# MLP hidden activations: the ScalarE/VectorE steps that form relu squared and split it into high and low float32r parts

A Trainium2 kernel in raw Bass, reviewed for correctness before it was run.

## The reference

~~~python
import math
import jax, jax.numpy as jnp
from jax import lax
import numpy as np
D_MODEL = 1024
BATCH = 1
SEQ = 1024
DEPTH = 2
DEC_BATCH = 8
DEC_SEQ = 4
PAST_LEN = 2048
PAGE_SIZE = 128
N_A_LAYERS = DEPTH // 2
N_B_LAYERS = DEPTH - N_A_LAYERS
SSM_GROUP = 16
SSM_GROUPS = D_MODEL // SSM_GROUP
SSM_STATE = 64
DT_MIN = 1e-3
DT_MAX = 1e-1
HEAD_DIM = 64
HEADS_PER_BRANCH = D_MODEL // HEAD_DIM
KV_HEADS_PER_BRANCH = 4
Q_PER_KV = HEADS_PER_BRANCH // KV_HEADS_PER_BRANCH
BRANCHES = ((128, 1), (512, 4), (2048, 16))
N_BRANCH = len(BRANCHES)
Q_WIDTH = N_BRANCH * HEADS_PER_BRANCH * HEAD_DIM
KV_WIDTH = N_BRANCH * 2 * KV_HEADS_PER_BRANCH * HEAD_DIM
ATTN_OUT = HEADS_PER_BRANCH * HEAD_DIM
D_FF = 4 * D_MODEL
ROPE_THETA = 10000.0
NORM_EPS = 1e-6
MAX_Q_BLOCK = 128
kernel_name = "yoco_s5_dilated_swa_decode_step"
def rmsnorm(x, g):
    xf = x.astype(jnp.float32)
    y = xf * lax.rsqrt(jnp.mean(xf * xf, axis=-1, keepdims=True) + NORM_EPS)
    return (y * g.astype(jnp.float32)).astype(x.dtype)
def rope(x, pos):
    half = HEAD_DIM // 2
    inv = ROPE_THETA ** (-jnp.arange(half, dtype=jnp.float32) / half)
    ang = pos[:, None] * inv[None, :]
    shp = (ang.shape[0],) + (1,) * (x.ndim - 3) + (half,)
    cos = jnp.cos(ang).reshape(shp)
    sin = jnp.sin(ang).reshape(shp)
    xf = x.astype(jnp.float32)
    x1, x2 = xf[..., :half], xf[..., half:]
    return jnp.concatenate([x1 * cos - x2 * sin, x2 * cos + x1 * sin], axis=-1).astype(x.dtype)
def s5_mixer(u, h0_re, h0_im, a_re, a_im, log_dt, b_re, b_im, c_re, c_im, d_skip, w_glu):
    f32 = jnp.float32
    n, t, _ = u.shape
    uf = u.astype(f32)
    ug = uf.reshape(n, t, SSM_GROUPS, SSM_GROUP)
    dt = jnp.exp(log_dt.astype(f32))[:, None]
    ar, ai = a_re.astype(f32), a_im.astype(f32)
    mag = jnp.exp(ar * dt)
    lr, li = mag * jnp.cos(ai * dt), mag * jnp.sin(ai * dt)
    den = ar * ar + ai * ai
    nr, ni = lr - 1.0, li
    zr = (nr * ar + ni * ai) / den
    zi = (ni * ar - nr * ai) / den
    br, bi = b_re.astype(f32), b_im.astype(f32)
    bbr = zr[..., None] * br - zi[..., None] * bi
    bbi = zr[..., None] * bi + zi[..., None] * br
    xr = jnp.einsum('ntgc,gpc->ntgp', ug, bbr)
    xi = jnp.einsum('ntgc,gpc->ntgp', ug, bbi)
    if h0_re is not None:
        h0r, h0i = h0_re.astype(f32), h0_im.astype(f32)
        xr = xr.at[:, 0].add(lr * h0r - li * h0i)
        xi = xi.at[:, 0].add(lr * h0i + li * h0r)
    a_r = jnp.broadcast_to(lr, xr.shape)
    a_i = jnp.broadcast_to(li, xr.shape)
    def combine(e1, e2):
        a1r, a1i, b1r, b1i = e1
        a2r, a2i, b2r, b2i = e2
        return (a2r * a1r - a2i * a1i, a2r * a1i + a2i * a1r,
                a2r * b1r - a2i * b1i + b2r, a2r * b1i + a2i * b1r + b2i)
    _, _, hr, hi = lax.associative_scan(combine, (a_r, a_i, xr, xi), axis=1)
    y = (jnp.einsum('ntgp,gcp->ntgc', hr, c_re.astype(f32))
         - jnp.einsum('ntgp,gcp->ntgc', hi, c_im.astype(f32)))
    y = y.reshape(n, t, D_MODEL) + d_skip.astype(f32) * uf
    y = jax.nn.gelu(y).astype(u.dtype)
    z = y @ w_glu
    out = z[..., :D_MODEL] * jax.nn.sigmoid(z[..., D_MODEL:])
    return out, hr[:, -1], hi[:, -1]
def sqrelu_mlp(x, w_up, w_down):
    return jnp.square(jax.nn.relu(x @ w_up)) @ w_down
def shared_kv(h, pos, kv_norm, w_kv):
    n, t, _ = h.shape
    kv = (rmsnorm(h, kv_norm) @ w_kv).reshape(n, t, N_BRANCH, 2, KV_HEADS_PER_BRANCH, HEAD_DIM)
    k = rope(kv[:, :, :, 0], pos)
    kvs = jnp.stack([k, kv[:, :, :, 1]], axis=3)
    return [kvs[:, :, g] for g in range(N_BRANCH)]
def dilated_prompt(q, kv, window, dil):
    b, s = q.shape[:2]
    m = window // dil
    L = s // dil
    bq = math.gcd(L, MAX_Q_BLOCK)
    nb = L // bq
    kw = bq + m
    qs = q.reshape(b, L, dil, KV_HEADS_PER_BRANCH, Q_PER_KV, HEAD_DIM).transpose(0, 2, 1, 3, 4, 5)
    qs = qs.reshape(b, dil, nb, bq, KV_HEADS_PER_BRANCH, Q_PER_KV, HEAD_DIM)
    kvs = kv.reshape(b, L, dil, 2, KV_HEADS_PER_BRANCH, HEAD_DIM).transpose(0, 2, 1, 3, 4, 5)
    kvs = jnp.pad(kvs, ((0, 0), (0, 0), (m, 0), (0, 0), (0, 0), (0, 0)))
    kidx = (jnp.arange(nb) * bq)[:, None] + jnp.arange(kw)[None, :]
    kb = kvs[:, :, kidx]
    qpos = (jnp.arange(nb) * bq)[:, None] + jnp.arange(bq)[None, :]
    kpos = kidx - m
    dist = qpos[:, :, None] - kpos[:, None, :]
    mask = (dist >= 0) & (dist <= m) & (kpos[:, None, :] >= 0)
    sc = jnp.einsum('bwnqgre,bwnjge->bwngrqj', qs, kb[:, :, :, :, 0],
                    preferred_element_type=jnp.float32) * (HEAD_DIM ** -0.5)
    sc = jnp.where(mask[None, None, :, None, None], sc, -jnp.inf)
    lse = jax.nn.logsumexp(sc, axis=-1)
    p = jnp.exp(sc - lse[..., None])
    o = jnp.einsum('bwngrqj,bwnjge->bwnqgre', p.astype(kv.dtype), kb[:, :, :, :, 1],
                   preferred_element_type=jnp.float32)
    o = o.reshape(b, dil, L, KV_HEADS_PER_BRANCH, Q_PER_KV, HEAD_DIM).transpose(0, 2, 1, 3, 4, 5)
    o = o.reshape(b, s, HEADS_PER_BRANCH, HEAD_DIM)
    lse = lse.transpose(0, 1, 2, 5, 3, 4).reshape(b, dil, L, KV_HEADS_PER_BRANCH, Q_PER_KV)
    lse = lse.transpose(0, 2, 1, 3, 4).reshape(b, s, HEADS_PER_BRANCH)
    return o, lse
def dilated_sample(q, kv_new, kv_past, window, dil):
    n, t = q.shape[:2]
    wp = kv_past.shape[1]
    m = window // dil
    kv_all = jnp.concatenate([kv_past.astype(kv_new.dtype), kv_new], axis=1)
    idx = wp + jnp.arange(t)[:, None] - dil * jnp.arange(m + 1)[None, :]
    valid = idx >= 0
    kg = kv_all[:, jnp.clip(idx, 0, None)]
    qh = q.reshape(n, t, KV_HEADS_PER_BRANCH, Q_PER_KV, HEAD_DIM)
    sc = jnp.einsum('ntgre,ntjge->ntgrj', qh, kg[:, :, :, 0],
                    preferred_element_type=jnp.float32) * (HEAD_DIM ** -0.5)
    sc = jnp.where(valid[None, :, None, None, :], sc, -jnp.inf)
    lse = jax.nn.logsumexp(sc, axis=-1)
    p = jnp.exp(sc - lse[..., None])
    o = jnp.einsum('ntgrj,ntjge->ntgre', p.astype(kv_new.dtype), kg[:, :, :, 1],
                   preferred_element_type=jnp.float32)
    return o.reshape(n, t, HEADS_PER_BRANCH, HEAD_DIM), lse.reshape(n, t, HEADS_PER_BRANCH)
def dilated_mixer(h, pos, kv_branches, kv_past, w_q, w_o):
    n, t, _ = h.shape
    q = rope((h @ w_q).reshape(n, t, N_BRANCH, HEADS_PER_BRANCH, HEAD_DIM), pos)
    outs, lses = [], []
    for g, (win, dil) in enumerate(BRANCHES):
        if kv_past is None:
            o, l = dilated_prompt(q[:, :, g], kv_branches[g], win, dil)
        else:
            o, l = dilated_sample(q[:, :, g], kv_branches[g], kv_past[g], win, dil)
        outs.append(o)
        lses.append(l)
    wts = jax.nn.softmax(jnp.stack(lses, axis=0), axis=0)
    o = jnp.einsum('gnth,gnthe->nthe', wts, jnp.stack(outs, axis=0))
    return o.reshape(n, t, ATTN_OUT).astype(h.dtype) @ w_o
def run_trunk(x, pos, h0_re, h0_im, kv_past, norm_mix, norm_ffn, ssm_a_re, ssm_a_im, ssm_log_dt,
              ssm_b_re, ssm_b_im, ssm_c_re, ssm_c_im, ssm_d, w_glu, kv_norm, w_kv, w_q, w_o,
              w_up, w_down, final_norm):
    h = x
    fin_re, fin_im = [], []
    kv = None
    for i in range(DEPTH):
        hn = rmsnorm(h, norm_mix[i])
        if i < N_A_LAYERS:
            a = i
            mix, hr, hi = s5_mixer(hn, None if h0_re is None else h0_re[a],
                                   None if h0_im is None else h0_im[a],
                                   ssm_a_re[a], ssm_a_im[a], ssm_log_dt[a], ssm_b_re[a], ssm_b_im[a],
                                   ssm_c_re[a], ssm_c_im[a], ssm_d[a], w_glu[a])
            fin_re.append(hr)
            fin_im.append(hi)
        else:
            if kv is None:
                kv = shared_kv(h, pos, kv_norm, w_kv)
            j = i - N_A_LAYERS
            mix = dilated_mixer(hn, pos, kv, kv_past, w_q[j], w_o[j])
        h = h + mix
        h = h + sqrelu_mlp(rmsnorm(h, norm_ffn[i]), w_up[i], w_down[i])
    return rmsnorm(h, final_norm), kv, jnp.stack(fin_re, axis=0), jnp.stack(fin_im, axis=0)
def setup_inputs(seed: int = 0) -> dict:
    key = jax.random.key(seed)
    ks = iter(jax.random.split(key, 40))
    f32 = jnp.float32
    def nrm(shape, scale):
        return jax.random.normal(next(ks), shape, f32) * scale
    kvb = lambda w: (DEC_BATCH, min(w, PAST_LEN), 2, KV_HEADS_PER_BRANCH, HEAD_DIM)
    sshape = (N_A_LAYERS, DEC_BATCH, SSM_GROUPS, SSM_STATE)
    return {
        "x_prompt": nrm((BATCH, SEQ, D_MODEL), 1.0),
        "x_sample": nrm((DEC_BATCH, DEC_SEQ, D_MODEL), 1.0),
        "cache_kv_w128": nrm(kvb(BRANCHES[0][0]), 1.0),
        "cache_kv_w512": nrm(kvb(BRANCHES[1][0]), 1.0),
        "cache_kv_w2048": nrm(kvb(BRANCHES[2][0]), 1.0),
        "state_ssm_re": nrm(sshape, 0.1),
        "state_ssm_im": nrm(sshape, 0.1),
        "norm_mix": 1.0 + nrm((DEPTH, D_MODEL), 0.01),
        "norm_ffn": 1.0 + nrm((DEPTH, D_MODEL), 0.01),
        "ssm_a_re": -0.5 + nrm((N_A_LAYERS, SSM_GROUPS, SSM_STATE), 0.01),
        "ssm_a_im": math.pi * jnp.arange(SSM_STATE, dtype=f32) + nrm((N_A_LAYERS, SSM_GROUPS, SSM_STATE), 0.01),
        "ssm_log_dt": jax.random.uniform(next(ks), (N_A_LAYERS, SSM_GROUPS), f32,
                                         math.log(DT_MIN), math.log(DT_MAX)),
        "ssm_b_re": nrm((N_A_LAYERS, SSM_GROUPS, SSM_STATE, SSM_GROUP), (2 * SSM_GROUP) ** -0.5),
        "ssm_b_im": nrm((N_A_LAYERS, SSM_GROUPS, SSM_STATE, SSM_GROUP), (2 * SSM_GROUP) ** -0.5),
        "ssm_c_re": nrm((N_A_LAYERS, SSM_GROUPS, SSM_GROUP, SSM_STATE), SSM_STATE ** -0.5),
        "ssm_c_im": nrm((N_A_LAYERS, SSM_GROUPS, SSM_GROUP, SSM_STATE), SSM_STATE ** -0.5),
        "ssm_d": nrm((N_A_LAYERS, D_MODEL), 1.0),
        "w_glu": nrm((N_A_LAYERS, D_MODEL, 2 * D_MODEL), D_MODEL ** -0.5),
        "kv_norm": 1.0 + nrm((D_MODEL,), 0.01),
        "w_kv": nrm((D_MODEL, KV_WIDTH), D_MODEL ** -0.5),
        "w_q": nrm((N_B_LAYERS, D_MODEL, Q_WIDTH), D_MODEL ** -0.5),
        "w_o": nrm((N_B_LAYERS, ATTN_OUT, D_MODEL), ATTN_OUT ** -0.5),
        "w_up": nrm((DEPTH, D_MODEL, D_FF), D_MODEL ** -0.5),
        "w_down": nrm((DEPTH, D_FF, D_MODEL), D_FF ** -0.5),
        "final_norm": 1.0 + nrm((D_MODEL,), 0.01),
    }
def reference(x_prompt, x_sample, cache_kv_w128, cache_kv_w512, cache_kv_w2048, state_ssm_re, state_ssm_im,
              norm_mix, norm_ffn, ssm_a_re, ssm_a_im, ssm_log_dt, ssm_b_re, ssm_b_im, ssm_c_re, ssm_c_im,
              ssm_d, w_glu, kv_norm, w_kv, w_q, w_o, w_up, w_down, final_norm):
    seq = x_prompt.shape[1]
    dec_seq = x_sample.shape[1]
    pos_p = jnp.arange(seq, dtype=jnp.float32)
    pos_s = PAST_LEN + jnp.arange(dec_seq, dtype=jnp.float32)
    y_prompt, kv_p, re_p, im_p = run_trunk(
        x_prompt, pos_p, None, None, None, norm_mix, norm_ffn, ssm_a_re, ssm_a_im, ssm_log_dt,
        ssm_b_re, ssm_b_im, ssm_c_re, ssm_c_im, ssm_d, w_glu, kv_norm, w_kv, w_q, w_o, w_up, w_down, final_norm)
    y_sample, kv_s, re_s, im_s = run_trunk(
        x_sample, pos_s, state_ssm_re, state_ssm_im, (cache_kv_w128, cache_kv_w512, cache_kv_w2048),
        norm_mix, norm_ffn, ssm_a_re, ssm_a_im, ssm_log_dt, ssm_b_re, ssm_b_im, ssm_c_re, ssm_c_im,
        ssm_d, w_glu, kv_norm, w_kv, w_q, w_o, w_up, w_down, final_norm)
    w0 = min(BRANCHES[0][0], seq)
    w1 = min(BRANCHES[1][0], seq)
    w2 = min(BRANCHES[2][0], seq)
    return (y_prompt, y_sample,
            kv_p[0][:, seq - w0:], kv_p[1][:, seq - w1:], kv_p[2][:, seq - w2:],
            kv_s[0], kv_s[1], kv_s[2],
            re_p, im_p, re_s, im_s)
_drawn_inputs = setup_inputs
def setup_inputs(seed=0):
    import zlib
    import numpy as np
    out = dict(_drawn_inputs(seed))
    spreads = {}
    factors = {'norm_mix': 5.684,
     'norm_ffn': 13.428,
     'ssm_a_re': 66.859,
     'kv_norm': 118.329,
     'final_norm': 189.446,
     'cache_kv_w128': 19.499,
     'cache_kv_w512': 22.314,
     'cache_kv_w2048': 27.212}
    for name, (base, spread) in spreads.items():
        noise = np.random.default_rng([zlib.crc32(name.encode()), seed]).standard_normal(out[name].shape)
        drawn = base * np.exp(spread * noise) if base else spread * noise
        out[name] = __import__('jax').numpy.asarray(drawn.astype(out[name].dtype))
    for name, factor in factors.items():
        out[name] = (out[name] * factor).astype(out[name].dtype)
    return out
~~~

## The kernel before

This version passed the check below.

Parts that the change does not touch are left out, as marked.

~~~python
import concourse.bass as bass
from concourse import mybir
from contextlib import ExitStack
F32 = mybir.dt.float32
F32R = mybir.dt.float32r
ACT = mybir.ActivationFunctionType
ALU = mybir.AluOpType
AX = mybir.AxisListType
D = 1024
SEQ = 1024
NS, TS = 8, 4
NSMP = NS * TS
NT = SEQ + NSMP
KT = D // 128
TG, TW = 3, NT // 3
G, PST, GC = 64, 64, 16
NQ = G // 2
L = 8
NCH = SEQ // L
FF = 4 * D
HD = 64
NKV = 4
EPS = 1e-6
BR = ((128, 1), (512, 4), (2048, 16))
NTT = SEQ // 128
NEG = -1.0e30
H_AT = 0
RS_AT = H_AT + KT * NT * 4
TMP_AT = RS_AT + NT * 4
SMALL_AT = TMP_AT + 2 * NT * 4
XH_AT = SMALL_AT + 4096
XL_AT = XH_AT + KT * NT * 4
HIDH_AT = XL_AT + KT * NT * 4
HIDL_AT = HIDH_AT + 4 * NT * 4
RAW_AT = HIDL_AT + 4 * NT * 4
WH_AT = RAW_AT + 2 * 8192
WL_AT = WH_AT + 2 * 8192
TOP_AT = WL_AT + 2 * 8192
class Signals:
    def __init__(self, m, phase):
        self.m, self.phase = m, phase
    def __call__(self, name):
        sem = self.m.nc.alloc_semaphore(name=f"{self.phase}_{name}")
        self.m.used.append(sem)
        return sem
class Chain:
    def __init__(self, eng, sem, n=0):
        self.eng, self.sem, self.n = eng, sem, n
    def __call__(self, ins):
        self.n += 1
        ins.then_inc(self.sem, 1)
        self.eng.wait_ge(self.sem, self.n)
def peeled(eng, n, body):
    body(0)
    with eng.Fori(1, n - 1) as i:
        body(i)
    body(n - 1)
class Mem:
    def __init__(self, nc, ctx):
        self.nc, self.used, self.base = nc, [], (nc.sbuf_base + 31) // 32 * 32
        self.norm_signals, self.norms = None, 0
        self.ps = ctx.enter_context(nc.psum_tensor("PS", [128, 8, 512], F32))
        self.h = self.at("H", [128, KT, NT], F32, H_AT)
        self.rs = self.at("RS", [128, NT], F32, RS_AT)
        self.tmp = self.at("TMP", [128, 2, NT], F32, TMP_AT)
        self.ident = self.at("IDENT", [128, 128], F32, SMALL_AT)
        self.ones = self.at("ONES", [128, 128], F32R, SMALL_AT + 512)
        self.gain = self.at("GAIN", [128, 7, KT], F32, SMALL_AT + 1024)
        self.eps = self.at("EPS", [128, 1], F32, SMALL_AT + 1280)
        self.xh = self.at("XH", [128, KT, NT], F32R, XH_AT)
        self.xl = self.at("XL", [128, KT, NT], F32R, XL_AT)
        self.hidh = self.at("HIDH", [128, 4, NT], F32R, HIDH_AT)
        self.hidl = self.at("HIDL", [128, 4, NT], F32R, HIDL_AT)
        self.raw = self.at("RAW", [128, 2, 2048], F32, RAW_AT)
        self.wh = self.at("WH", [128, 2, 2048], F32R, WH_AT)
        self.wl = self.at("WL", [128, 2, 2048], F32R, WL_AT)
    def clear_signals(self):
        self.nc.clear_and_free_semaphores(self.used)
        self.nc.all_engine_barrier()
        self.used = []
    def at(self, name, shape, dt, offset):
        return self.nc.alloc_sbuf_tensor_at(name, shape, dt, offset=self.base + offset)
    def dram(self, name, shape):
        return self.nc.dram_tensor(name, shape, F32).ap()
class Ahead:
    def __init__(self, nc, m, sig, loads):
        self.nc, self.m, self.loads = nc, m, loads
        self.w_in, self.w_hi, self.w_lo = [sig("w_in0"), sig("w_in1")], sig("w_hi"), sig("w_lo")
        self.per_slot = 16 * len([s for s, _, _ in loads if s == 0])
    def load(self, sp, slot=None):
        for at, dst, src in self.loads:
            if slot is None or at == slot:
                sp.dma_start(dst, src).then_inc(self.w_in[at], 16)
    def hi(self, act, slot=None):
        for s in range(2) if slot is None else (slot,):
            act.wait_ge(self.w_in[s], self.per_slot)
            self.nc.scalar.activation(self.m.wh[:, s, :], self.m.raw[:, s, :], ACT.Copy).then_inc(self.w_hi, 1)
    def lo(self, dve, slot=None):
        for s in range(2) if slot is None else (slot,):
            dve.wait_ge(self.w_hi, s + 1)
            self.nc.vector.tensor_tensor(self.m.wl[:, s, :], self.m.raw[:, s, :], f32(self.m.wh[:, s, :]),
                                         ALU.subtract).then_inc(self.w_lo, 1)
G_MIX0, G_MIX1, G_FFN0, G_FFN1, G_KV, G_FIN, G_SKIP = range(7)
def f32(ap):
    return ap.bitcast(F32)
class Norm:
    def __init__(self, nc, m, gain, at, frees=0, sums=0):
        if m.norm_signals is None:
            sig = Signals(m, "nm")
            m.norm_signals = [sig(n) for n in ("x_free", "x_hi", "x_lo", "squared", "gathered", "parts", "summed", "mean", "final")]
        self.x_free, self.x_hi, self.x_lo, self.squared, self.gathered, self.parts, self.summed, self.mean, self.final = m.norm_signals
        self.nc, self.m, self.gain, self.n = nc, m, gain, m.norms
        m.norms += 1
        self.at8, self.at7, self.at2, self.frees, self.sums = KT * self.n, (KT - 1) * self.n, 2 * self.n, frees, sums
        self.sq = m.at(f"SQ{self.n}", [128, 2, NT], F32, at)
        self.sqr = m.at(f"SQR{self.n}", [128, 2, NT], F32R, at)
    def hi(self, act, k):
        scale = 1.0 if self.gain is None else self.m.gain[:, self.gain, k:k + 1]
        self.nc.scalar.activation(self.m.xh[:, k, :], self.m.h[:, k, :], ACT.Copy, scale=scale).then_inc(self.x_hi, 1)
    def lo(self, dve, k):
        m = self.m
        dve.wait_ge(self.x_hi, self.at8 + k + 1)
        if self.gain is None:
            ins = self.nc.vector.tensor_tensor(m.xl[:, k, :], m.h[:, k, :], f32(m.xh[:, k, :]), ALU.subtract)
        else:
            ins = self.nc.vector.scalar_tensor_tensor(out=m.xl[:, k, :], in0=m.h[:, k, :], scalar=m.gain[:, self.gain, k:k + 1],
                                                      in1=f32(m.xh[:, k, :]), op0=ALU.mult, op1=ALU.subtract)
        ins.then_inc(self.x_lo, 1)
    def ready(self, pe, k):
        pe.wait_ge(self.x_lo, self.at8 + k + 1)
    def square(self, act, k):
        if k >= 2:
            act.wait_ge(self.gathered, self.at7 + k - 1)
        self.nc.scalar.activation(self.sq[:, 0 if k else 1, :], self.m.h[:, k, :], ACT.Square).then_inc(self.squared, 1)
    def gather(self, dve, k):
        if k == 0:
            return
        dve.wait_ge(self.squared, self.at8 + k + 1)
        if k >= 2:
            dve.wait_ge(self.gathered, self.at7 + k - 1)
        self.nc.vector.tensor_tensor(self.sq[:, 1, :], self.sq[:, 1, :], self.sq[:, 0, :], ALU.add).then_inc(self.gathered, 1)
    def split_sum(self, dve):
        dve.wait_ge(self.gathered, self.at7 + KT - 1)
        self.nc.vector.tensor_copy(self.sqr[:, 0, :], self.sq[:, 1, :]).then_inc(self.parts, 1)
        dve.wait_ge(self.parts, self.at2 + 1)
        self.nc.vector.tensor_tensor(self.sqr[:, 1, :], self.sq[:, 1, :], f32(self.sqr[:, 0, :]), ALU.subtract).then_inc(self.parts, 1)
    def sum_up(self, pe, outs):
        pe.wait_ge(self.parts, self.at2 + 2)
        for out, lo in outs:
            n = out.shape[1]
            for part in range(2):
                mm = self.nc.tensor.matmul(out, self.m.ones[:], self.sqr[:, part, lo:lo + n], start=(part == 0), stop=(part == 1))
        mm.then_inc(self.summed, 1)
def product(nc, m, bank, wh, wl, xh, xl, kn, sem, ready=None, freed=None, ts=range(TG)):
    for k in range(kn):
        if ready:
            ready(k)
        for t in ts:
            c = slice(t * TW, (t + 1) * TW)
            out = m.ps[:, bank + t, 0:TW]
            nc.tensor.matmul(out, wh(k), xh[:, k, c], start=(k == 0), stop=False)
            nc.tensor.matmul(out, wh(k), xl[:, k, c], start=False, stop=False)
        for t in ts:
            c = slice(t * TW, (t + 1) * TW)
            mm = nc.tensor.matmul(m.ps[:, bank + t, 0:TW], wl(k), xh[:, k, c], start=False, stop=(k == kn - 1))
        if freed is not None and k < kn - 1:
            mm.then_inc(freed, 1)
    if sem is not None:
        mm.then_inc(sem, 1)
def banks(m, s):
    return m.ps[:, 3 * s:3 * s + 3, 0:TW]
def cols3(ap):
    return ap.rearrange("p (t c) -> p t c", t=TG)
def mlp_ahead(nc, m, phase, w_up):
    up_v = w_up.rearrange("(k p) n -> p k n", p=128)
    return Ahead(nc, m, Signals(m, phase), [(j, m.raw[:, j, :].rearrange("p (k n) -> p k n", k=KT),
                                             up_v[:, :, 256 * j:256 * j + 256]) for j in range(2)])
def mlp_phase(nc, m, block, phase, ahead, norm, free, w_up, w_down, tail):
    NC_ = FF // 512
    up_v = w_up.rearrange("(k p) n -> p k n", p=128)
    down_v = w_down.rearrange("(k p) n -> p k n", p=128)
    sig = Signals(m, phase)
    w_in, w_hi, w_lo, done = ahead.w_in, ahead.w_hi, ahead.w_lo, sig("done")
    relu, sq, hid_hi, hid_lo, added = sig("relu"), sig("sq"), sig("hid_hi"), sig("hid_lo"), sig("added")
    lifted, inverse = sig("lifted"), sig("inverse")
    USED = (2, 4, 8, 12)
    tail.done, tail.added, tail.w_lo, tail.inverse = done, added, w_lo, inverse
    def load(sp, c, j):
        raw = m.raw[:, j % 2, :]
        if j < 2:
            src = up_v[:, :, bass.ds(c * 512 + 256 * j, 256)]
            dst = raw.rearrange("p (k n) -> p k n", k=KT)
        else:
            src = down_v[:, bass.ds(c * 4, 4), 512 * (j - 2):512 * (j - 1)]
            dst = raw.rearrange("p (k n) -> p k n", k=4)
        sp.dma_start(dst, src).then_inc(w_in[j % 2], 16)
    def is_last(c):
        return isinstance(c, int) and c == NC_ - 1
    @block.sync
    def _(sp):
        def body(c):
            for j in range(4):
                if is_last(c) and j >= 2:
                    continue
                sp.wait_ge(w_lo, 4 * c + j + 1)
                load(sp, c + (j + 2) // 4, (j + 2) % 4)
        peeled(sp, NC_, body)
        tail.load(sp)
    @block.scalar
    def _(act):
        def split_hi(c, j):
            act.wait_ge(w_in[j % 2], 16 * (2 * c + j // 2) + 16)
            nc.scalar.activation(m.wh[:, j % 2, :], m.raw[:, j % 2, :], ACT.Copy).then_inc(w_hi, 1)
        def body(c):
            for j in range(4):
                if j < 2:
                    for i in (2 * j, 2 * j + 1):
                        act.wait_ge(done, 12 * c + i + 1)
                        if i or not isinstance(c, int) or c:
                            act.wait_ge(sq, 4 * c + i)
                        nc.scalar.activation(cols3(m.tmp[:, 0, :]), banks(m, i % 2), ACT.Relu).then_inc(relu, 1)
                        act.wait_ge(sq, 4 * c + i + 1)
                        nc.scalar.activation(m.hidh[:, i, :], m.tmp[:, 1, :], ACT.Copy).then_inc(hid_hi, 1)
                if is_last(c) and j >= 2:
                    for f in range(4 * (j - 2), 4 * (j - 1)):
                        tail.act(act, f)
                    continue
                act.wait_ge(done, 12 * c + USED[j])
                split_hi(c + (j + 2) // 4, (j + 2) % 4)
        peeled(act, NC_, body)
    @block.vector
    def _(dve):
        def split_lo(c, j):
            dve.wait_ge(w_hi, 4 * c + j + 1)
            nc.vector.tensor_tensor(m.wl[:, j % 2, :], m.raw[:, j % 2, :], f32(m.wh[:, j % 2, :]),
                                    ALU.subtract).then_inc(w_lo, 1)
        def mean(part):
            dve.wait_ge(norm.summed, norm.sums + part + 1)
            if part == 0:
                ins = nc.vector.tensor_scalar(m.rs[:, 0:SEQ].rearrange("p (b n) -> p b n", b=2), m.ps[:, 6:8, :], 1.0 / D, EPS,
                                              ALU.mult, ALU.add)
            else:
                ins = nc.vector.tensor_scalar(m.rs[:, SEQ:NT], m.ps[:, 6, 0:NSMP], 1.0 / D, EPS, ALU.mult, ALU.add)
            ins.then_inc(norm.mean, 1)
        norm.split_sum(dve)
        def body(c):
            first = isinstance(c, int) and c == 0
            for j in range(4):
                if j < 2:
                    for i in (2 * j, 2 * j + 1):
                        dve.wait_ge(relu, 4 * c + i + 1)
                        if i or not first:
                            dve.wait_ge(hid_lo, 4 * c + i)
                        nc.vector.tensor_tensor(m.tmp[:, 1, :], m.tmp[:, 0, :], m.tmp[:, 0, :],
                                                ALU.mult).then_inc(sq, 1)
                        dve.wait_ge(hid_hi, 4 * c + i + 1)
                        nc.vector.tensor_tensor(m.hidl[:, i, :], m.tmp[:, 1, :], f32(m.hidh[:, i, :]),
                                                ALU.subtract).then_inc(hid_lo, 1)
                        if first and i in (1, 2):
                            mean(i - 1)
                else:
                    for i in range(4):
                        f = 4 * (j - 2) + i
                        if first:
                            dve.wait_ge(norm.mean, norm.sums + 2)
                            nc.vector.tensor_tensor(m.h[:, f, :], m.h[:, f, :], m.rs[:], ALU.mult).then_inc(lifted, 1)
                        dve.wait_ge(done, 12 * c + 4 + f + 1)
                        if first:
                            dve.wait_ge(lifted, f + 1)
                        else:
                            dve.wait_ge(added, 8 * c - 7 + f)
                        hv = cols3(m.h[:, f, :])
                        nc.vector.tensor_tensor(hv, banks(m, f % 2), hv, ALU.add).then_inc(added, 1)
                        if is_last(c):
                            tail.dve(dve, f)
                if is_last(c) and j >= 2:
                    continue
                split_lo(c + (j + 2) // 4, (j + 2) % 4)
            if first:
                nc.vector.reciprocal(m.rs[:], m.rs[:]).then_inc(inverse, 1)
        peeled(dve, NC_, body)
    @block.tensor
    def _(pe):
        def body(c):
            first = isinstance(c, int) and c == 0
            for j in range(4):
                pe.wait_ge(w_lo, 4 * c + j + 1)
                wh, wl = m.wh[:, j % 2, :], m.wl[:, j % 2, :]
                if j < 2:
                    for i in (2 * j, 2 * j + 1):
                        if i >= 2:
                            pe.wait_ge(relu, 4 * c + i - 1)
                        elif first:
                            pe.wait_ge(*free[i])
                        else:
                            pe.wait_ge(added, 8 * c - 1 + i)
                        o = 128 * (i % 2)
                        product(nc, m, 3 * (i % 2), lambda k: wh[:, 256 * k + o:256 * k + o + 128],
                                lambda k: wl[:, 256 * k + o:256 * k + o + 128], m.xh, m.xl, KT, done,
                                (lambda k: norm.ready(pe, k)) if first and i == 0 else None)
                        if first and i == 1:
                            norm.sum_up(pe, [(m.ps[:, 6, :], 0), (m.ps[:, 7, :], 512)])
                        if first and i == 2:
                            pe.wait_ge(norm.mean, norm.sums + 1)
                            norm.sum_up(pe, [(m.ps[:, 6, 0:NSMP], SEQ)])
                else:
                    for i in range(4):
                        f = 4 * (j - 2) + i
                        if f < 2:
                            pe.wait_ge(relu, 4 * c + 3 + f)
                        else:
                            pe.wait_ge(added, 8 * c + f - 1)
                        o = 128 * i
                        for k in range(4):
                            if f == 0:
                                pe.wait_ge(hid_lo, 4 * c + k + 1)
                            for t in range(TG):
                                q = slice(t * TW, (t + 1) * TW)
                                w = wh[:, 512 * k + o:512 * k + o + 128]
                                out = m.ps[:, 3 * (f % 2) + t, 0:TW]
                                nc.tensor.matmul(out, w, m.hidh[:, k, q], start=(k == 0), stop=False)
                                nc.tensor.matmul(out, w, m.hidl[:, k, q], start=False, stop=False)
                            for t in range(TG):
                                q = slice(t * TW, (t + 1) * TW)
                                mm = nc.tensor.matmul(m.ps[:, 3 * (f % 2) + t, 0:TW],
                                                      wl[:, 512 * k + o:512 * k + o + 128],
                                                      m.hidh[:, k, q], start=False, stop=(k == 3))
                        mm.then_inc(done, 1)
        peeled(pe, NC_, body)
def mix_blocks(w, b, gated):
    wv = w.rearrange("(k p) n -> p k n", p=128)
    if gated:
        return [(0, wv[:, :, bass.ds(b * 128 + D, 128)]), (128, wv[:, :, bass.ds(b * 128, 128)])]
    return [(0, wv[:, :, bass.ds(b * 256, 256)])]
def mix_ahead(nc, m, phase, w, gated):
    sig = Signals(m, phase)
    raw = lambda s: m.raw[:, s, :].rearrange("p (k n) -> p k n", k=KT)
    loads = [(s, raw(s)[:, :, c:c + v.shape[2]], v) for s in range(2) for c, v in mix_blocks(w, s, gated)]
    return Ahead(nc, m, sig, loads)
def mix_product_phase(nc, m, block, phase, w, gated, ahead, norm, w_next, before=None, ready=None):
    NB = KT if gated else KT // 2
    sig = Signals(m, phase)
    w_in, w_hi, w_lo = ahead.w_in, ahead.w_hi, ahead.w_lo
    done, added = sig("done"), sig("added")
    if gated:
        gate, gated_out = sig("gate"), sig("gated_out")
    per_load = 32 if gated else 16
    x_ops = (m.xl, m.xh) if before else (m.xh, m.xl)
    def load(sp, b, s):
        dst = m.raw[:, s, :].rearrange("p (k n) -> p k n", k=KT)
        for c, v in mix_blocks(w, b, gated):
            sp.dma_start(dst[:, :, c:c + v.shape[2]], v).then_inc(w_in[s], 16)
    def last(c):
        return isinstance(c, int) and c == NB // 2 - 1
    def loop(eng, body):
        if NB // 2 > 2:
            peeled(eng, NB // 2, body)
        else:
            body(0)
            body(1)
    @block.sync
    def _(sp):
        def body(c):
            for s in range(2):
                sp.wait_ge(w_lo, 2 * c + s + 1)
                if last(c):
                    w_next.load(sp, s)
                else:
                    load(sp, 2 * c + s + 2, s)
        loop(sp, body)
    @block.scalar
    def _(act):
        def split_hi(b2, s):
            act.wait_ge(w_in[s], per_load * b2 + per_load)
            nc.scalar.activation(m.wh[:, s, :], m.raw[:, s, :], ACT.Copy).then_inc(w_hi, 1)
        def body(c):
            for s in range(2):
                if gated:
                    act.wait_ge(done, 4 * c + 2 * s + 1)
                    if s or not isinstance(c, int) or c:
                        act.wait_ge(gated_out, 2 * c + s)
                    nc.scalar.activation(cols3(m.tmp[:, 0, :]), banks(m, 0), ACT.Sigmoid).then_inc(gate, 1)
                if last(c) and s:
                    for k in range(KT):
                        if k < KT - 1:
                            act.wait_ge(norm.x_free, norm.frees + k + 1)
                        else:
                            act.wait_ge(done, 2 * NB)
                        act.wait_ge(added, k + 1)
                        norm.hi(act, k)
                    w_next.hi(act, 1)
                    for k in range(KT):
                        norm.square(act, k)
                else:
                    act.wait_ge(done, 4 * c + 2 * s + 2)
                    if last(c):
                        w_next.hi(act, 0)
                    else:
                        split_hi(c + 1, s)
        loop(act, body)
    @block.vector
    def _(dve):
        def split_lo(n, s):
            dve.wait_ge(w_hi, n + 1)
            nc.vector.tensor_tensor(m.wl[:, s, :], m.raw[:, s, :], f32(m.wh[:, s, :]),
                                    ALU.subtract).then_inc(w_lo, 1)
        def add_gated(c, s):
            dve.wait_ge(gate, 2 * c + s + 1)
            dve.wait_ge(done, 4 * c + 2 * s + 2)
            if s or not isinstance(c, int) or c:
                dve.wait_ge(added, 2 * c + s)
            nc.vector.tensor_tensor(cols3(m.tmp[:, 1, :]), banks(m, 1), cols3(m.tmp[:, 0, :]),
                                    ALU.mult).then_inc(gated_out, 1)
            dve.wait_ge(gated_out, 2 * c + s + 1)
            hv = m.h[:, bass.ds(2 * c + s, 1), :].rearrange("p a n -> p (a n)")
            nc.vector.tensor_tensor(hv, hv, m.tmp[:, 1, :], ALU.add).then_inc(added, 1)
        def add(c, s, i):
            dve.wait_ge(done, 4 * c + 2 * s + i + 1)
            hv = m.h[:, bass.ds(4 * c + 2 * s + i, 1), :].rearrange("p a (t n) -> p (a t) n", t=TG)
            nc.vector.tensor_tensor(hv, banks(m, i), hv, ALU.add).then_inc(added, 1)
        def body(c):
            for s in range(2):
                if not gated:
# ... lines 424 to 481 left out
EY_AT = XH_AT + 1024
W_AT = XL_AT + 1024
XS_AT = HIDH_AT
U2_AT = WH_AT
XR_AT = TOP_AT + 4192
GS_AT = XR_AT + 6144
PW_AT = RS_AT
CRI_AT = PW_AT + 2 * 9 * NQ * 4
LAM_AT = CRI_AT + 2 * NQ * GC * 4
SX_AT = LAM_AT + 4 * NQ * 4
WT_AT = SX_AT + 2 * NS * NQ * 4
RSQ_AT = WT_AT + 4 * L * GC * 4
UC = NCH + 2 * NS
SEG = 8
NSEG = NCH // SEG
TWO_PI_INV = 0.15915494309189535
MAGIC = 12582912.0
PI_PARTS = (6.28125, 0.0019340515136718750, 1.2556659146e-06)
PI_MAX = 3.1415925
# ... lines 501 to 592 left out
def s5_phase(nc, m, block, s, f, a, outs, ahead):
    ps = m.ps
    S = lambda i: s.scr[:, i, :]
    xp = a["x_prompt"][0].rearrange("(p t) d -> p t d", p=128)
    xs_rows = a["x_sample"].rearrange("n t d -> (n t) d")
    UNITS = 2 * (L + 1)
    OWN_KEPT = range(3, KT - 1)
# ... lines 600 to 695 left out
    def _(act):
        def square(t):
# ... lines 698 to 700 left out
            if t >= 2:
                act.wait_ge(f.squared, t - 1)
            nc.scalar.activation(s.junk[:, t % 2], s.xt[:, t, :], ACT.Square, accum_out=s.rsq[:, 0, TS + t:TS + t + 1]).then_inc(f.squared, 1)
        def root(x):
            act.wait_ge(f.rs_step, 5 * x + 1)
# ... lines 706 to 1207 left out
RO = 4
N_IT, LEAD = 12, 6
N_GR, N_STEPS = 12, 96
CHUNKS = ((0, 384), (384, 384), (768, NT - 768))
KIND = ("kv", "kv", "kv", "q0", "q0", "q0", "vt", "q1", "q1", "q1", "kt", "st")
# ... lines 1213 to 1299 left out
N_PARTS = (1, 2, 1)
# ... lines 1301 to 1367 left out
class Mixing:
    LATE = 2
    BANKS = (2, 7)
# ... lines 1371 to 1579 left out
class SampleKeys:
# ... lines 1581 to 1597 left out
    def turn(self, pe, c):
# ... lines 1599 to 1606 left out
        for n in range(2):
            for x in range(2):
                mm = self.nc.tensor.transpose(ps[:, c % 2, 256 * n + 128 * x:256 * n + 128 * x + 128],
                                              self.tile(u, 2 * h + n, j, 128 * x, 128), self.m.ident[:])
# ... lines 1611 to 1634 left out
def attention_phase(nc, m, block, s, a, outs, w, norm, mlp, mix, keys_s):
# ... lines 1636 to 1738 left out
    def _(act):
# ... lines 1740 to 1796 left out
        act.wait_ge(norm.mean, norm.sums + 1)
        nc.scalar.activation(m.tmp[:, 1, :], m.tmp[:, 0, :], ACT.Ln).then_inc(root, 1)
        act.wait_ge(root, 1)
        nc.scalar.activation(s.rsv[:], m.tmp[:, 1, :], ACT.Exp, scale=-0.5).then_inc(root, 1)
        for i in range(2, N_IT + LEAD):
            if i == 6:
# ... lines 1803 to 1820 left out
    def _(dve):
        def norm_tables():
            dve.wait_ge(root, 2)
            step = Chain(dve, rs_step)
            step(nc.vector.tensor_tensor(m.tmp[:, 1, :], s.rsv[:], s.rsv[:], ALU.mult))
            step(nc.vector.tensor_tensor(m.tmp[:, 1, :], m.tmp[:, 1, :], m.tmp[:, 0, :], ALU.mult))
            step(nc.vector.tensor_scalar(m.tmp[:, 1, :], m.tmp[:, 1, :], -0.5, 1.5, ALU.mult, ALU.add))
            step(nc.vector.tensor_tensor(s.rsv[:], s.rsv[:], m.tmp[:, 1, :], ALU.mult))
            dve.wait_ge(tables_in, 32)
            for x in range(2):
# ... lines 1831 to 1914 left out
        dve.wait_ge(norm.summed, norm.sums + 1)
        nc.vector.tensor_scalar(cols3(m.tmp[:, 0, :]), banks(m, 1), 1.0 / D, EPS, ALU.mult, ALU.add).then_inc(norm.mean, 1)
        for i in range(N_IT + LEAD):
            if i == 4:
# ... lines 1919 to 2030 left out
KV_AT = ((4, 0, 2, 5, 7, 1, 3, 6, 8), (9, 10, 12, 6, 7, 11, 5, 4, 2))
PIECES = {0: (0, 1), 1: (2,), 2: (3, 4), 3: (5,), 4: (6, 7), 5: (8, 9), 6: (10, 11)}
RING = (0, 1, 2, 3, 0, 1, 2, 3, 0, 1, 0, 1)
KV_LATE = {(5, 6): 3, (6, 3): 3, (6, 7): 4, (7, 4): 4, (7, 8): 2}
# ... lines 2035 to 2351 left out
def final_phase(nc, m, block, outs, tail):
# ... lines 2353 to 2358 left out
    F = lambda i: fs[:, i, :]
# ... lines 2360 to 2362 left out
    def _(pe):
# ... lines 2364 to 2379 left out
        pe.wait_ge(norm.gathered, norm.at7 + KT - 1)
        columns(6, norm.sq[:, 1], f32(m.ones[:, 0:1]))
        for t in range(3, 9):
            pe.wait_ge(kept0, t - 2)
# ... lines 2384 to 2450 left out
_SHAPES = [(1, SEQ, D), (NS, TS, D)] + [(1, min(w, SEQ), 2, NKV, HD) for w, _ in BR] + [(NS, TS, 2, NKV, HD)] * 3 \
# ... lines 2452 to 2480 left out
def kernel(**inputs):
# ... lines 2482 to 2487 left out
    aps = {n: nc.dram_tensor(n, v.shape, F32, kind="ExternalInput").ap() for n, v in arrays.items()}
    outs = [nc.dram_tensor(f"out_{i}", s, F32, kind="ExternalOutput").ap() for i, s in enumerate(_SHAPES)]
# ... lines 2490 to 2493 left out
~~~

## The change

In the MLP phase, ScalarE now forms the rounded high half of relu² itself, by applying `ACT.Square` to the relu output in `m.tmp[:, 0, :]`. It no longer waits for VectorE's fp32 square and copies that. The two engines can then square the same relu tile side by side, which shortens the ScalarE–VectorE handoff for each hidden block. VectorE still computes the full fp32 square in `m.tmp[:, 1, :]` and subtracts the rounded half to get the low half. An added wait on `hid_hi` protects the relu tile from being overwritten while ScalarE's own square is still reading it.

~~~diff
--- before.py
+++ after.py
@@ -217,11 +217,12 @@
                     for i in (2 * j, 2 * j + 1):
                         act.wait_ge(done, 12 * c + i + 1)
                         if i or not isinstance(c, int) or c:
                             act.wait_ge(sq, 4 * c + i)
+                            act.wait_ge(hid_hi, 4 * c + i)
                         nc.scalar.activation(cols3(m.tmp[:, 0, :]), banks(m, i % 2), ACT.Relu).then_inc(relu, 1)
-                        act.wait_ge(sq, 4 * c + i + 1)
-                        nc.scalar.activation(m.hidh[:, i, :], m.tmp[:, 1, :], ACT.Copy).then_inc(hid_hi, 1)
+                        act.wait_ge(relu, 4 * c + i + 1)
+                        nc.scalar.activation(m.hidh[:, i, :], m.tmp[:, 0, :], ACT.Square).then_inc(hid_hi, 1)
                 if is_last(c) and j >= 2:
                     for f in range(4 * (j - 2), 4 * (j - 1)):
                         tail.act(act, f)
                     continue
~~~

## The check

The check is the build for the chip, then a run in the instruction-level simulator with its race detector on. The run must end, and the outputs must be finite and agree with the reference within bounds. The ways it can end:

A. it passes
B. a data race: two accesses to the same memory (SBUF, PSUM or DRAM) that nothing orders, a PSUM bank conflict among them
C. a semaphore race: a wait that different increments can meet, or an increment or clear that is not ordered with a wait and can change what the wait sees
D. deadlock or hang: instructions wait on each other for ever, whether the build finds the cycle, the simulator stops, or the run times out
E. NaN or inf turns up in an output or on the way
F. wrong values: finite, but they differ from the reference by more than the check allows
G. a read of memory that was never written or still holds another tile's data, or an access out of bounds
H. the build refuses the kernel: no space, an operand or instruction that the hardware rules do not allow, or a check of the builder such as low-precision accumulation
I. the chip stops the program with an error

## The review, before the run

The change touches only ScalarE's hidden-block loop. VectorE's and TensorE's sides stay as they were, so each ordering they drew from ScalarE's old waits has to be derived again.

**`m.tmp[:, 0, :]`.** Relu writes it. VectorE's multiply and ScalarE's Square read it. Square is preceded by `act.wait_ge(relu, 4 * c + i + 1)`, so its read after write is covered. The next Relu waits `sq >= 4c+i` and the new `hid_hi >= 4c+i`, so both earlier readers have finished. At c=0, i=0 there is no earlier reader within the phase. Safe.

**`m.hidh[:, i, :]`.** The write at (c, i) must follow the previous chunk's down matmuls. `act.wait_ge(done, 12 * c + i + 1)` comes after all 12 products of chunk c-1. It must also follow VectorE's earlier subtraction, which read `hidh`. The down product waits `hid_lo >= 4c+k+1` for every k before it raises `done`, so that is covered transitively. In chunk 0, `done >= 1` needs every `x_lo`, so VectorE's earlier work is complete up to the last `x_lo`, which leaves out the norm's gather and `split_sum`. The norm scratch cannot overlap the early `hidh` blocks, because nothing orders TensorE's read of `sqr` after product 1 against the old code's write of `hidh[:, 0]`, and the old version passed the check. Safe.

**`m.tmp[:, 1, :]`.** This place deserves the least trust. VectorE runs:

- `tensor_tensor(m.tmp[:, 1, :], m.tmp[:, 0, :], m.tmp[:, 0, :], ALU.mult).then_inc(sq, 1)`
- `dve.wait_ge(hid_hi, 4 * c + i + 1)`
- `tensor_tensor(m.hidl[:, i, :], m.tmp[:, 1, :], f32(m.hidh[:, i, :]), ALU.subtract)`

The third line reads what the first wrote, and no VectorE wait on `sq` stands between them. Before the change, `hid_hi` carried that order. ScalarE waited `sq >= 4c+i+1` before the Copy that raised `hid_hi`, so the chain was multiply, `sq`, Copy, `hid_hi`, subtract.

Now `hid_hi` number 4c+i+1 depends only on `relu`. ScalarE's remaining `sq` wait asks for 4c+i, one short. At c=0, i=0, `relu` reaches 1 and VectorE starts the multiply while ScalarE starts Square. Square raises `hid_hi` to 1 whether or not `sq` has reached 1. VectorE may then start the subtraction with the multiply's writes still in flight. The same gap recurs for every i in every chunk, in both MLP phases.

Sharing an engine does not close the gap. The Trainium skill's "VectorE: DVE Perf Modes" page says the drain between VectorE instructions does not make a same-engine read after write safe, and that the tail of a just-written tile was measured stale. The kernel follows that rule everywhere else:

- `Chain` waits after each step.
- `split_sum` waits `parts` before its subtraction.
- `add_gated` waits `gated_out` before reading `tmp[:, 1]`.
- The first chunk waits `lifted` before adding.

A `dve.wait_ge(sq, 4 * c + i + 1)` before the subtraction would restore the order.

**Reuse of `tmp[:, 1]`.** The next multiply waits `hid_lo >= 4c+i`, so the write after read is covered.

**Semaphore counts.** `relu`, `sq`, `hid_hi` and `hid_lo` each rise four times per chunk. Every new threshold is met by an earlier ScalarE instruction, so there is no cycle. Each semaphore keeps a single incrementing engine.

**PSUM.** TensorE's bank reuse still waits on `relu` and `added`, both unchanged.

**Numerics.** Square of the relu output, rounded to float32r, is the same value up to rounding. The low half is taken against the actual `hidh`, so it absorbs any last-bit difference. Shapes and the output dtype match the old Copy, and Square is already used in the norm.

Chances: A 7%, B 87%, C 1%, D 1%, E 1%, F 2%, G 0%, H 1%, I 0%.

Forecast: B

## The result

The version failed with a data race.

~~~text
RaceCondition: Single-core race (core 0)
READ(TMP_51) without proper synchronization with prior op WRITE(TMP_51) which is DVE instruction #345, but this READ is only synchronized with DVE instructions through #343.
Prior Instruction I-3965 : DVE TensorTensor wait:S[mlp0_relu]>=1 out=[dt.float32@TMP_51_set+1056:[[2112, 128], [1, 1056]]] in=[dt.float32@TMP_51_set:[[2112, 128], [1, 1056]], dt.float32@TMP_51_set:[[2112, 128], [1, 1056]]] op=AluOpType.mult  update:S[mlp0_sq]++1
Current Instruction I-3967 : DVE TensorTensor wait:S[mlp0_hid_hi]>=1 out=[dt.float32r@HIDL_59_set:[[4224, 128], [1, 1056]]] in=[dt.float32@TMP_51_set+1056:[[2112, 128], [1, 1056]], dt.float32@HIDH_58_set:[[4224, 128], [1, 1056]]] op=AluOpType.subtract  update:S[mlp0_hid_lo]++1
~~~

## The repair

A later version passed the same check. Against the failing version:

~~~diff
--- before.py
+++ after.py
@@ -248,18 +248,19 @@
             first = isinstance(c, int) and c == 0
             for j in range(4):
                 if j < 2:
                     for i in (2 * j, 2 * j + 1):
                         dve.wait_ge(relu, 4 * c + i + 1)
                         if i or not first:
                             dve.wait_ge(hid_lo, 4 * c + i)
                         nc.vector.tensor_tensor(m.tmp[:, 1, :], m.tmp[:, 0, :], m.tmp[:, 0, :],
                                                 ALU.mult).then_inc(sq, 1)
+                        dve.wait_ge(sq, 4 * c + i + 1)
                         dve.wait_ge(hid_hi, 4 * c + i + 1)
                         nc.vector.tensor_tensor(m.hidl[:, i, :], m.tmp[:, 1, :], f32(m.hidh[:, i, :]),
                                                 ALU.subtract).then_inc(hid_lo, 1)
                         if first and i in (1, 2):
                             mean(i - 1)
                 else:
                     for i in range(4):
                         f = 4 * (j - 2) + i
                         if first:
~~~

## Why

The fault is a read after write on VectorE that lost its only ordering edge. The two instructions are in the vector block of `mlp_phase`:

- `nc.vector.tensor_tensor(m.tmp[:, 1, :], m.tmp[:, 0, :], m.tmp[:, 0, :], ALU.mult).then_inc(sq, 1)`
- `nc.vector.tensor_tensor(m.hidl[:, i, :], m.tmp[:, 1, :], f32(m.hidh[:, i, :]), ALU.subtract).then_inc(hid_lo, 1)`

Between them stood only `dve.wait_ge(hid_hi, 4 * c + i + 1)`. VectorE never waited on its own `sq`.

In the passing version the order came through ScalarE. It waited `act.wait_ge(sq, 4 * c + i + 1)` before the Copy that raised `hid_hi`. So `hid_hi` at 4c+i+1 implied `sq` at 4c+i+1, and that implied a finished multiply.

The change replaced this with `act.wait_ge(relu, 4 * c + i + 1)` and made ScalarE square `m.tmp[:, 0, :]` directly. `hid_hi` now says only that ScalarE's square is done. ScalarE's remaining wait, `act.wait_ge(sq, 4 * c + i)`, reaches no further than the preceding block's multiply, and at c = 0, i = 0 it is skipped.

The message matches the first trip. The multiply waits `mlp0_relu` for 1 and the subtraction waits `mlp0_hid_hi` for 1. With threshold 4c+i+1, both give c = 0, i = 0. The events are:

1. Relu raises `relu` to 1.
2. VectorE's multiply (I-3965) and ScalarE's Square are both released.
3. Square raises `hid_hi` to 1 without regard to `sq`.
4. The subtraction (I-3967) is released and reads `TMP_51_set+1056`, the second row of `m.tmp`, which I-3965 writes.

The detector finds the multiply at DVE #345 and the reader synchronized only through #343.

The repair adds one line before the existing wait: `dve.wait_ge(sq, 4 * c + i + 1)`. Only the multiply raises `sq`, once per block. The new wait is therefore met exactly when this block's multiply has completed, on every i of every chunk. This is a cure, because the missing dependency now exists as a semaphore wait. VectorE waits on an increment from its own earlier instruction, so no cycle arises. The `hid_hi` wait must stay, since the subtraction also reads `m.hidh[:, i, :]`.

The other changed ScalarE lines do not cause the race directly. The added `hid_hi` wait guards `m.tmp[:, 0, :]` against the next Relu, and the `relu` wait orders Square after Relu. The repair leaves both alone.

Restoring ScalarE's wait on `sq` at 4c+i+1 before Square would also restore the order, at the cost of the overlap (not run).

Instruction #343 is the `tensor_copy` in `split_sum`, two VectorE instructions before the multiply. The failing run shows only the first trip; that later trips and the second MLP phase have the same gap follows from the code. The pass after the one-line repair shows that no other failure of the check lay behind this one.

## On a chip

It may do harm, though nothing here shows that it does. The Trainium skill's "VectorE: DVE Perf Modes" page reports that on trn2, with no semaphore between two VectorE instructions, a copy that read the tail of a just-written tile got stale columns. The subtraction here starts at the first of 1056 columns and reads them in the order in which the multiply writes them, so that measurement does not show this pair to be hit. If it were hit, columns of `hidl` would be formed from the previous contents of `m.tmp[:, 1, :]`. Whether it is hit depends on whether the `hid_hi` wait is met before the multiply's writes have landed, and on how closely the subtraction's reads follow those writes. No run here measured either on a chip.

## The review in hindsight

The review was right in letter and in cause. The deciding step was to ask again what `hid_hi` stands for after ScalarE's waits changed: "Now `hid_hi` number 4c+i+1 depends only on `relu`." It followed the old chain from multiply to `sq` to Copy to `hid_hi` to subtract, and saw that the middle link was gone although no VectorE line had been edited.

It then checked the remaining `sq` wait by number and found it "one short", and it refused to count engine order as ordering. Its examples from the same file, `Chain`, `split_sum` and `add_gated`, show the kernel's own rule of waiting on a semaphore between dependent VectorE instructions.

The first trip it worked, c = 0 and i = 0, is the one in the tool's message, and the wait it proposed is the line the repair adds. Its claim that the kernel follows the rule "everywhere else" cannot be read off the printed lines alone, with so many left out. The safe verdicts on `m.tmp[:, 0, :]`, `hidh`, the counts and the numerics are borne out by the pass of the repaired version.

## What to carry to other kernels

When a producer is changed so that it no longer waits on some semaphore, list every consumer that relied on that wait through the producer's own increment. A wait on one engine can be the only thing that orders two instructions on another.

Treat two dependent VectorE instructions as unordered unless a wait or an explicit drain between them proves that the first has completed, even when they are neighbours in code order. A wait on some other event, as on `hid_hi` here, does not prove it unless that event itself can come only after the first has completed. When work is moved to run in parallel, write out afresh what each surviving semaphore value now proves.
